# Decoder block with gated linear attention, latent attention and gated feed-forward

A Trainium2 kernel in raw Bass, and a series of changes to it. Each change is traced through the code, then its result is given.

The sync engine streams weight panels from HBM into four `raw` slots, the scalar and vector engines split each panel into a high and a low part in the two `whi`/`wlo` slots, and the tensor engine multiplies each weight block of a panel with three products. Panels are numbered across the whole kernel, so `lo_done` and `used` count finished splits and consumed panels, and each stage waits on those counts to reuse a slot. After the first norm and the latent projections, loops run over eight pairs of latent-attention heads, four gated-linear-attention heads, four merge turns, four output turns, 22 feed-forward turns and the down projection. PSUM banks receive the matmuls, and the scalar and vector engines read them out under named semaphores. A `Chain` on each of the gpsimd, scalar and vector engines makes that engine wait for its own earlier instruction where one of its results feeds the next.

## The inputs

The reference program's inputs, by name, type and shape:

~~~text
x: float32 [1, 256, 2048]
meta_tokens: float32 [16, 2048]
norm1_g: float32 [1, 2048]
w_in: float32 [1, 2048, 11344]
gla_gate_w2: float32 [1, 16, 1024]
gla_gate_b: float32 [1, 1024]
gla_onorm_g: float32 [1, 512]
w_branch_a: float32 [1, 2048, 2048]
q_a_norm_g: float32 [1, 512]
w_uq: float32 [1, 512, 3072]
kv_a_norm_g: float32 [1, 512]
w_ukv: float32 [1, 512, 4096]
q_norm_g: float32 [1, 192]
k_norm_g: float32 [1, 192]
w_branch_b: float32 [1, 2048, 2048]
w_out: float32 [1, 2048, 2048]
norm2_g: float32 [1, 2048]
w_gate_up: float32 [1, 2048, 11264]
w_down: float32 [1, 5632, 2048]
~~~

## The kernel

This version passes the check below. Parts that the changes do not touch are left out, as marked.

~~~python
from contextlib import ExitStack
import numpy as np
import concourse.bass as bass
from concourse import mybir
F32 = mybir.dt.float32
F32R = mybir.dt.float32r
I32 = mybir.dt.int32
ACT = mybir.ActivationFunctionType
ALU = mybir.AluOpType
P = 128
D = 2048
META = 16
SEQ = 256
L = META + SEQ
KT = D // P
EPS = 1e-6
GLA_HEADS, DK, DV, RANK, TAU, CHUNK = 4, 256, 512, 16, 16.0, 64
HEADS, LORA, NOPE, ROPE, DVM = 16, 512, 128, 64, 128
QK = NOPE + ROPE
LT = LORA // P
FF = 5632
FT = FF // P
NEG = -1e30
C_Q, C_K, C_V, C_R = 0, 1024, 2048, 4096
C_LR = 6144
C_CQ = C_LR + RANK
C_CKV = C_CQ + LORA
C_KR = C_CKV + LORA
C_ZA = C_KR + ROPE
C_ZB = C_ZA + D
PANEL = 2048
RAW, SPL = 4, 2
PAIRS = HEADS // 2
P_LAT = 1
P_MLA, N_MLA = P_LAT + 8, 4
P_GLA, N_GLA = P_MLA + N_MLA * PAIRS, 12
P_MRG, N_MRG = P_GLA + N_GLA * GLA_HEADS, 12
P_OUT, N_OUT = P_MRG + N_MRG * 4, 4
P_FF, N_FF = P_OUT + N_OUT * 4, 4
P_DN, N_DN = P_FF + N_FF * (FF // 256), 4
PANELS = P_DN + N_DN * (FT // 4)
G_1, G_2, G_O, G_QA, G_KVA, G_QN, G_QR, G_KN, G_KR, G_B, G_ALL = 0, 16, 32, 36, 40, 44, 45, 46, 47, 48, 56
TOK = ((0, META), (META, META + P), (META + P, L))
def wait(eng, sem, value):
    if isinstance(value, int) and value <= 0:
        return
    eng.wait_ge(sem, value)
class Chain:
    def __init__(self, eng, sem):
        self.eng, self.sem, self.total, self.base, self.k = eng, sem, 0, 0, 0
    def link(self, ins):
        self.k += 1
        ins.then_inc(self.sem, 1)
        self.eng.wait_ge(self.sem, self.base + self.k)
    def enter(self, turn, per):
        self.close()
        self.base, self.per = turn * per + self.total, per
    def leave(self, turns):
        assert self.k == self.per, (self.k, self.per)
        self.total += turns * self.per
        self.base, self.k = self.total, 0
    def close(self):
        self.total += self.k
        self.base, self.k = self.total, 0
def build(nc, x, meta, w_in, w2, w_a, w_uq, w_ukv, w_b, w_out, w_gu, w_dn, gains, consts, out):
    ctx = ExitStack()
    with ctx:
        def sem(name):
            return ctx.enter_context(nc.semaphore(name))
        BASE = 16512
        top = [0]
        def put(name, shape, dt=F32, at=None):
            size = -(-4 * int(np.prod(shape[1:])) // 32) * 32
            if at is None:
                at = top[0]
                top[0] += size
            return nc.alloc_sbuf_tensor_at(name, list(shape), dt, offset=BASE + at)
        raw = [put(f"raw{s}", [P, PANEL]) for s in range(RAW)]
        whi = [put(f"whi{s}", [P, PANEL], F32R) for s in range(SPL)]
        wlo = [put(f"wlo{s}", [P, PANEL], F32R) for s in range(SPL)]
        ident = put("ident", [P, P])
        ones = put("ones", [P, P])
        gain = put("gain", [P, G_ALL])
        tick = put("tick", [P, 1])
        after_const = top[0]
        rot2 = put("rot2", [P, P])
        halves = put("halves", [P, 2, P])
        dup = put("dup", [ROPE, 2, P])
        causal = put("causal", [P, L])
        cos2 = put("cos2", [P, L])
        sin2 = put("sin2", [P, L])
        inchunk = put("inchunk", [P, P], I32)
        keep = put("keep", [P, L])
        h_hi = put("h_hi", [P, KT, L], F32R)
        h_lo = put("h_lo", [P, KT, L], F32R)
        mixers = top[0]
# ... lines 97 to 203 left out
        psum = ctx.enter_context(nc.psum_tensor("psum", [P, 8, 512], F32))
        def pair(b, n):
            return psum[:, b:b + 2, 0:n]
# ... lines 207 to 212 left out
        def after(p0, per, i, j):
            return i * per + (p0 + j + 1)
        def raw_value(p0, per, i, j):
            p = p0 + j
            return i * (16 * per // RAW) + 16 * (p // RAW + 1)
        def slot(p0, j, n):
            return (p0 + j) % n
        UQ_PARTS = ((0, NOPE, 0), (NOPE, QK, LT * 2 * NOPE))
        def uq_part(t, a, b, at, from_raw):
            if from_raw:
                return t[:, 0:LT * 2 * QK].rearrange("p (k h c) -> p k h c", k=LT, h=2)[:, :, :, a:b]
            return t[:, at:at + LT * 2 * (b - a)].rearrange("p (k h c) -> p k h c", k=LT, h=2)
        S = {}
        def s(name):
            if name not in S:
                S[name] = sem(name)
            return S[name]
        @block.sync
        def _(sp):
            def load(p0, per, i, j, dst, src):
                if p0 + j >= RAW:
                    sp.wait_ge(lo_done, after(p0, per, i, j) - RAW)
                sp.dma_start(dst, src).then_inc(raw_in[slot(p0, j, RAW)], 16)
            def wide(p0, per, i, j, w, row0, col0):
                dst = raw[slot(p0, j, RAW)][:, :].rearrange("p (k c) -> p k c", k=8)
                src = w[row0:row0 + 8 * P, :].rearrange("(k p) c -> p k c", p=P)[:, :, bass.ds(col0, 256)]
                load(p0, per, i, j, dst, src)
            sp.dma_start(ident[:, :], consts["ident"]).then_inc(s("ident_in"), 16)
            sp.dma_start(xm[:, :], meta).then_inc(s("xm_in"), 16)
            xv = x.rearrange("o (t p) d -> p (o t) d", p=P)
            for f in range(4):
                sp.dma_start(xn[:, :, f * 512:(f + 1) * 512], xv[:, :, f * 512:(f + 1) * 512]).then_inc(s(f"xn_in{f}"), 16)
            sp.dma_start(gain[:, :], gains).then_inc(s("gain_in"), 16)
            small = raw[0][:, 0:KT * (RANK + ROPE)].rearrange("p (k c) -> p k c", k=KT)
            wk = w_in.rearrange("(k p) c -> p k c", p=P)
            sp.dma_start(small[:, :, 0:RANK], wk[:, :, C_LR:C_LR + RANK]).then_inc(s("lr_in"), 16)
            sp.dma_start(small[:, :, RANK:], wk[:, :, C_KR:C_KR + ROPE]).then_inc(raw_in[0], 16)
            for j in range(3):
                wide(P_LAT, 8, 0, j, w_in, (j % 2) * 8 * P, C_CQ + 256 * (j // 2))
            for t, name in ((rot2, "rot2"), (halves, "halves"), (dup, "dup"), (causal, "causal"), (cos2, "cos2"), (sin2, "sin2"),
                            (inchunk, "inchunk"), (keep, "keep")):
                sp.dma_start(t[:], consts[name]).then_inc(s(f"const_{name}"), 16)
            for j in range(3, 8):
                wide(P_LAT, 8, 0, j, w_in, (j % 2) * 8 * P, C_CQ + 256 * (j // 2))
            uq = w_uq.rearrange("(k p) c -> p k c", p=P)
            ukv = w_ukv.rearrange("(k p) c -> p k c", p=P)
            with sp.Fori(0, PAIRS) as i:
                uq_col, ukv_col = sp.snap(i * (2 * QK)), sp.snap(i * 512)
                load(P_MLA, N_MLA, i, 0, raw[slot(P_MLA, 0, RAW)][:, 0:LT * 2 * QK].rearrange("p (k c) -> p k c", k=LT),
                     uq[:, :, bass.ds(uq_col, 2 * QK)])
                load(P_MLA, N_MLA, i, 1, raw[slot(P_MLA, 1, RAW)][:, :].rearrange("p (k c) -> p k c", k=LT),
                     ukv[:, :, bass.ds(ukv_col, 512)])
                for kh in range(2):
                    wide(P_MLA, N_MLA, i, 2 + kh, w_in, kh * 8 * P, i * 256 + C_ZB)
            with sp.Fori(0, GLA_HEADS) as i:
                for j, col in enumerate((C_K, C_Q)):
                    for kh in range(2):
                        wide(P_GLA, N_GLA, i, 2 * j + kh, w_in, kh * 8 * P, i * DK + col)
                    if j == 0:
                        sp.wait_ge(s("om_out"), PAIRS)
                        sp.dma_start(w2h[:, :], w2[:, bass.ds(i * DK, DK)]).then_inc(s("w2_in"), 16)
                for b in range(2):
                    for kh in range(2):
                        wide(P_GLA, N_GLA, i, 4 + 2 * b + kh, w_in, kh * 8 * P, i * DV + (C_V + 256 * b))
                for b in range(2):
                    for kh in range(2):
                        wide(P_GLA, N_GLA, i, 8 + 2 * b + kh, w_in, kh * 8 * P, i * DV + (C_R + 256 * b))
            with sp.Fori(0, 4) as i:
                for b in range(2):
                    for j, (w, col) in enumerate(((w_in, C_ZA), (w_a, 0), (w_b, 0))):
                        for kh in range(2):
                            step = P >> j
                            at = (i * (512 // step) + 256 * b // step) * step + col if j else i * 512 + (col + 256 * b)
                            wide(P_MRG, N_MRG, i, 6 * b + 2 * j + kh, w, kh * 8 * P, at)
            with sp.Fori(0, 4) as i:
                for b in range(2):
                    for kh in range(2):
                        wide(P_OUT, N_OUT, i, 2 * b + kh, w_out, kh * 8 * P, i * 512 + 256 * b)
                    sp.wait_ge(used, after(P_MRG, N_MRG, 3, 11))
                    sp.wait_ge(used, after(P_OUT, N_OUT, i, 2 * b + 1) - N_OUT)
                    sp.dma_start(xs[:, b], xv[:, :, bass.ds(i * 512 + 256 * b, 256)]).then_inc(s(f"xs_in{b}"), 16)
            with sp.Fori(0, FF // 256) as i:
                for j in range(2):
                    for kh in range(2):
                        wide(P_FF, N_FF, i, 2 * j + kh, w_gu, kh * 8 * P, i * 256 + FF * j)
            dn = w_dn.rearrange("(g k p) c -> g p k c", p=P, k=4)
            with sp.Fori(0, FT // 4) as i:
                for c in range(4):
                    load(P_DN, N_DN, i, c, raw[slot(P_DN, c, RAW)][:, :].rearrange("p (k c) -> p k c", k=4),
                         dn[bass.ds(i, 1), :, :, c * 512:(c + 1) * 512].rearrange("g p k c -> p (g k) c"))
            ov = out.rearrange("o (t p) d -> p (o t) d", p=P)
            for c in range(4):
                sp.wait_ge(s("yn_done"), 2 * (c + 1))
                sp.dma_start(ov[:, :, c * 512:(c + 1) * 512], yn[:, c % 2]).then_inc(s(f"out_done{c}"), 16)
            for c in range(4):
                sp.wait_ge(s(f"out_done{c}"), 16)
        @block.gpsimd
        def _(pool):
            own = Chain(pool, pool_own)
            def mult(o, a):
                return nc.gpsimd.tensor_tensor(o, a, a, ALU.mult)
            nc.gpsimd.memset(ones[:, :], 1.0).then_inc(s("ones_set"), 1)
            pool.wait_ge(s("lat_lo"), 2)
            with pool.Fori(0, PAIRS) as i:
# ... lines 317 to 319 left out
                pool.wait_ge(s("qr_out"), i + 1)
                mult(qrsq[:, :], qr[:, :]).then_inc(s("mla_sq"), 1)
                pool.wait_ge(s("kn_out"), i + 1)
                mult(knsq[:, :, :], kn[:, :, :]).then_inc(s("mla_sq"), 1)
            with pool.Fori(0, GLA_HEADS) as i:
                pool.wait_ge(s("o_out"), i + 1)
                og = o_gla[:, bass.ds(i * 4, 4), :]
                nc.gpsimd.tensor_tensor(osq[:, :, :], og, og, ALU.mult).then_inc(s("o_sq"), 1)
            pool.wait_ge(used, after(P_MRG, N_MRG, 3, 11))
            own.link(nc.gpsimd.memset(ssum[:, :, :], 0.0))
            with pool.Fori(0, 4) as i:
# ... lines 331 to 340 left out
        def _(act):
            own = Chain(act, act_own)
            A = nc.scalar.activation
            def split(p0, per, i, j, n=PANEL, uq=False):
                if p0 + j >= PANELS and isinstance(i, int) and i == 0:
                    return
# ... lines 347 to 355 left out
                last.then_inc(hi_done, 1)
            def panel_over(p0, per, i, j, uq=False):
                split(p0, per, i, j + SPL, uq=uq)
                act.wait_ge(used, after(p0, per, i, j))
            def rstd(o, sums, n):
                own.link(A(o, sums, ACT.Ln, bias=EPS, scale=1.0 / n))
                return A(o, o, ACT.Exp, scale=-0.5)
# ... lines 363 to 376 left out
            A(lrT[:, :], psum[0:RANK, 0, 0:L], ACT.Copy).then_inc(s("lr_out"), 1)
            A(kr[:, :], psum[0:ROPE, 1, 0:L], ACT.Copy).then_inc(s("kr_out"), 1)
            for b in range(4):
                side, lo, n = (0, META, SEQ) if b < 2 else (1, 0, L)
# ... lines 381 to 383 left out
                if b % 2:
                    act.wait_ge(s("lat_sums"), side + 1)
                    rstd(rlat[:, side, lo:L], psum[:, 6 + side, 0:n], LORA).then_inc(s("rlat_done"), 1)
                    act.wait_ge(s("lat_done"), side + 1)
                    A((cq_hi if side == 0 else ckv_hi)[:, :, :], lat[:, side, :, lo:L], ACT.Copy).then_inc(s("lat_hi"), 1)
            def pt_out(i):
                act.wait_ge(s("p_turned"), i)
# ... lines 391 to 394 left out
            def om_out(i):
                act.wait_ge(s("pv_done"), i)
                dst = o_mla[:, bass.ds(i * 2 - 2, 2), :]
                A(dst, psum[:, 5, :].rearrange("p (h q) -> p h q", h=2), ACT.Copy).then_inc(s("om_out"), 1)
            def mla_turn(i, first, last):
                panel_over(P_MLA, N_MLA, i, 0)
                A(qn[:, :, :], psum[:, 0, :].rearrange("p (h q) -> p h q", h=2), ACT.Copy).then_inc(s("qn_out"), 1)
                if not first:
                    pt_out(i)
                panel_over(P_MLA, N_MLA, i, 1)
                A(qr[:, :], psum[:, 1, 0:SEQ], ACT.Copy).then_inc(s("qr_out"), 1)
                A(qrg[:, :], psum[:, 1, 0:SEQ], ACT.Copy, scale=gain[:, G_QR:G_QR + 1]).then_inc(s("qrg_out"), 1)
                A(kn[:, :, :], pair(2, L), ACT.Copy).then_inc(s("kn_out"), 1)
                if not first:
                    om_out(i)
                A(vm0[:, :, :], psum[0:META, 1, SEQ:2 * SEQ].rearrange("p (h d) -> p h d", h=2), ACT.Copy)
                A(vm[:, :, :, :].rearrange("p t h d -> p (t h d)"), psum[:, 7, :], ACT.Copy).then_inc(s("vm_out"), 1)
                panel_over(P_MLA, N_MLA, i, 2, uq=not last)
                act.wait_ge(s("norm_sums"), i + 1)
                own.link(A(rq[:, :, :], psum[:, 4, :].rearrange("p (h q) -> p h q", h=2), ACT.Ln, bias=EPS, scale=1.0 / QK))
                A(rq[:, :, :], rq[:, :, :], ACT.Exp, scale=-0.5).then_inc(s("rq_done"), 1)
                own.link(A(rk[:, :, :], pair(5, L), ACT.Ln, bias=EPS, scale=1.0 / QK))
                A(rk[:, :, :], rk[:, :, :], ACT.Exp, scale=-0.5).then_inc(s("rk_done"), 1)
                panel_over(P_MLA, N_MLA, i, 3)
                A(zb[:, bass.ds(i * 2, 2), :], pair(0, SEQ), ACT.Copy).then_inc(s("zb_out"), 1)
                act.wait_ge(s("nb_done"), i + 1)
                for h in range(2):
                    A(sc0[:, h, :], sc0[:, h, :], ACT.Exp, bias=nb[:, 2 * h:2 * h + 1], scale=QK ** -0.5,
                      accum_out=sm[:, 2 * h:2 * h + 1])
                    A(sc1[:, h, :], sc1[:, h, :], ACT.Exp, bias=nb[:, 2 * h + 1:2 * h + 2], scale=QK ** -0.5,
                      accum_out=sm[:, 2 * h + 1:2 * h + 2]).then_inc(s("p_exp"), 1)
# ... lines 426 to 435 left out
            def gla_turn(i, per):
                own.enter(i, per)
                panel_over(P_GLA, N_GLA, i, 0)
                act.wait_ge(s("logits"), i + 1)
                for dt in range(2):
                    bias = gain[:, bass.ds(i * 2 + (G_B + dt), 1)]
                    A(gx[:, dt, :], psum[:, 6 + dt, 0:L], ACT.Identity, bias=bias)
                    last = A(gl[:, dt, :], psum[:, 6 + dt, 0:L], ACT.Abs, bias=bias)
                last.then_inc(s("logits_out"), 1)
                act.wait_ge(s("logits_out"), i + 1)
                own.link(A(gl[:, :, :], gl[:, :, :], ACT.Exp, scale=-1.0))
                A(gl[:, :, :], gl[:, :, :], ACT.Ln, bias=1.0).then_inc(s("gl_done"), 1)
                panel_over(P_GLA, N_GLA, i, 1)
                act.wait_ge(s("decay"), i + 1)
                A(eb[:, :, :], gb[:, :, :], ACT.Exp, scale=1.0 / TAU)
                A(enb[:, :, :], gb[:, :, :], ACT.Exp, scale=-1.0 / TAU)
                kr3 = kf[:, :, 0:META + 3 * CHUNK]
                A(kr3, kr3, ACT.Exp, scale=1.0 / TAU).then_inc(s("decay_exp"), 1)
                for j in (2, 3, 4, 5):
                    panel_over(P_GLA, N_GLA, i, j)
                vout = nc.scalar.activation
                wait(act, s("o_added"), i)
                vout(va[:, :, 0:256], pair(0, 256), ACT.Copy)
                vout(va0[:, 0:256], psum[0:META, 4, 0:256], ACT.Copy).then_inc(s("v_out"), 1)
                act.wait_ge(s("kd_turned"), i + 1)
                A(kdn[:, 0, :], psum[:, 6, 0:DK], ACT.Copy)
                A(kdn0[:, :], psum[0:META, 6, DK:2 * DK], ACT.Copy)
                A(kdn[0:CHUNK, 1, :], psum[0:CHUNK, 7, 0:DK], ACT.Copy).then_inc(s("kdn_out"), 1)
                panel_over(P_GLA, N_GLA, i, 6)
                panel_over(P_GLA, N_GLA, i, 7)
                vout(va[:, :, 256:512], pair(2, 256), ACT.Copy)
                vout(va0[:, 256:512], psum[0:META, 5, 0:256], ACT.Copy).then_inc(s("v_out"), 1)
                panel_over(P_GLA, N_GLA, i, 8)
                panel_over(P_GLA, N_GLA, i, 9)
                wait(act, s("gated"), i)
                A(sr[:, 0:2, :], pair(0, SEQ), ACT.Silu).then_inc(s("sr_out"), 1)
                panel_over(P_GLA, N_GLA, i, 10)
                act.wait_ge(s("o_added"), i + 1)
                A(o_gla[:, bass.ds(i * 4, 4), :], psum[:, 6:8, :].rearrange("p b (v q) -> p (b v) q", q=SEQ), ACT.Copy).then_inc(s("o_out"), 1)
                panel_over(P_GLA, N_GLA, i, 11)
                A(sr[:, 2:4, :], pair(2, SEQ), ACT.Silu).then_inc(s("sr_out"), 1)
                act.wait_ge(s("o_sums"), i + 1)
                own.link(A(ro, psum[:, 4, 0:SEQ], ACT.Ln, bias=EPS, scale=1.0 / DV))
                A(ro, ro, ACT.Exp, scale=-0.5).then_inc(s("ro_done"), 1)
            pt_out(PAIRS)
            om_out(PAIRS)
# ... lines 482 to 488 left out
            with act.Fori(0, 4) as i:
                for b in range(2):
# ... lines 491 to 494 left out
                    A(sa[:, :, :], pair(0, SEQ), ACT.Sigmoid).then_inc(s("sa_done"), 1)
                    A(sb[:, :, :], zb[:, bass.ds(i * 4 + 2 * b, 2), :], ACT.Sigmoid).then_inc(s("sb_done"), 1)
                    for j in range(2, 6):
                        panel_over(P_MRG, N_MRG, i, 6 * b + j)
                    act.wait_ge(s("mf_done"), blk + 1)
                    A(m_hi[:, bass.ds(i * 4 + 2 * b, 2), :], mf[:, :, :], ACT.Copy).then_inc(s("m_hi_done"), 1)
            with act.Fori(0, 4) as i:
                for j in range(4):
# ... lines 503 to 508 left out
            with act.Fori(0, FF // 256) as i:
# ... lines 510 to 515 left out
                act.wait_ge(s("af_done"), i + 1)
                A(a_hi[:, bass.ds(i * 2, 2), :], af[:, :, :], ACT.Copy).then_inc(s("a_hi_done"), 1)
            last_turn = FT // 4 - 1
            with act.Fori(0, last_turn) as i:
# ... lines 520 to 530 left out
        def _(dve):
            own = Chain(dve, dve_own)
            V = nc.vector
            def split(p0, per, i, j, n=PANEL, uq=False):
                dve.wait_ge(hi_done, after(p0, per, i, j))
                k = slot(p0, j, SPL)
# ... lines 537 to 543 left out
                last.then_inc(lo_done, 1)
            def panel_over(p0, per, i, j, uq=False):
                split(p0, per, i, j + SPL, uq=uq)
                dve.wait_ge(used, after(p0, per, i, j))
# ... lines 548 to 567 left out
            V.tensor_tensor(krsq[:, :], kr[:, :], kr[:, :], ALU.mult).then_inc(s("kr_sq"), 1)
            V.tensor_scalar(krg[:, :], kr[:, :], gain[0:ROPE, G_KR:G_KR + 1], None, ALU.mult).then_inc(s("krg_done"), 1)
            for b in range(4):
                side, lo = (0, META) if b < 2 else (1, 0)
# ... lines 572 to 584 left out
                if b % 2:
# ... lines 586 to 593 left out
                    V.tensor_tensor(lw[:, :, :], lat[:, side, :, lo:L], hi[:, :, :].bitcast(F32),
                                    ALU.subtract).then_inc(s("lat_lo"), 1)
            def half(h):
                return slice(ROPE * h, ROPE * h + ROPE)
            def mla_turn(i, last_one):
                panel_over(P_MLA, N_MLA, i, 0)
                panel_over(P_MLA, N_MLA, i, 1)
                panel_over(P_MLA, N_MLA, i, 2, uq=not last_one)
                dve.wait_ge(s("norm_sums"), i + 1)
                dve.wait_ge(s("qrg_out"), i + 1)
                V.tensor_tensor(qc[:, :], qrg[:, :], cos2[:, META:L], ALU.mult)
                own.link(V.tensor_tensor(qsn[:, :], sin2[:, META:L], psum[:, 7, 0:SEQ], ALU.mult))
                own.link(V.tensor_tensor(qc[:, :], qc[:, :], qsn[:, :], ALU.add))
                dve.wait_ge(s("rq_done"), i + 1)
                for h in range(2):
                    V.scalar_tensor_tensor(qs[:, h, :], qn[:, h, :], gain[:, G_QN:G_QN + 1], rq[:, h, :], ALU.mult, ALU.mult)
                    V.tensor_tensor(qrs[half(h), :], qc[half(h), :], rq[half(h), h, :], ALU.mult)
                dve.wait_ge(s("rk_done"), i + 1)
                for h in range(2):
                    V.scalar_tensor_tensor(ks[:, h, :], kn[:, h, :], gain[:, G_KN:G_KN + 1], rk[:, h, :], ALU.mult, ALU.mult)
                    last = V.tensor_tensor(krs[half(h), h, :], krr[half(h), :], rk[half(h), h, :], ALU.mult)
                last.then_inc(s("qk_done"), 1)
                panel_over(P_MLA, N_MLA, i, 3)
                dve.wait_ge(s("scores"), i + 1)
                wait(dve, s("p_turned"), i)
                dve.wait_ge(s("const_causal"), 16)
                V.memset(tick[:, :], 0.0)
                for h in range(2):
                    V.tensor_tensor_reduce(out=sc0[:, h, :], in0=psum[:, 4 + h, 0:META + P], in1=causal[:, P:L], scale=1.0,
                                           scalar=-3e38, op0=ALU.add, op1=ALU.max, accum_out=mx[:, 2 * h:2 * h + 1])
                    last = V.tensor_tensor_reduce(out=sc1[:, h, :], in0=psum[:, 4 + h, META + P:META + P + L], in1=causal[:, :],
                                                  scale=1.0, scalar=-3e38, op0=ALU.add, op1=ALU.max,
                                                  accum_out=mx[:, 2 * h + 1:2 * h + 2])
                own.link(last)
                V.tensor_scalar(nb[:, :], mx[:, :], -(QK ** -0.5), None, ALU.mult).then_inc(s("nb_done"), 1)
                dve.wait_ge(s("p_exp"), 2 * i + 2)
                own.link(V.reciprocal(rs[:, :], sm[:, :]))
                for h in range(2):
                    V.tensor_scalar(sc0[:, h, :], sc0[:, h, :], rs[:, 2 * h:2 * h + 1], None, ALU.mult)
                    last = V.tensor_scalar(sc1[:, h, :], sc1[:, h, :], rs[:, 2 * h + 1:2 * h + 2], None, ALU.mult)
                last.then_inc(s("p_done"), 1)
            for h in range(2):
                V.memset(krs[half(1 - h), h, :], 0.0)
            with dve.Fori(0, PAIRS - 1) as i:
                own.enter(i, 4)
                mla_turn(i, False)
            own.leave(PAIRS - 1)
            own.enter(0, 4)
            mla_turn(PAIRS - 1, True)
            own.leave(1)
            dve.wait_ge(s("om_out"), PAIRS)
            dve.wait_ge(s("const_keep"), 16)
            own.link(V.memset(am[:, :, :], 0.0))
            def gla_turn(i):
                own.enter(i, 6)
                panel_over(P_GLA, N_GLA, i, 0)
                dve.wait_ge(s("gl_done"), i + 1)
                own.link(V.scalar_tensor_tensor(gx[:, :, :], gx[:, :, :], 0.0, gl[:, :, :], ALU.min, ALU.subtract))
                for dt in range(2):
                    last = V.tensor_tensor_scan(gb[:, dt, :], keep[:, :], gx[:, dt, :], 0.0, ALU.mult, ALU.add)
                own.link(last)
                for dt in range(2):
                    V.tensor_tensor(kf[:, dt, 0:META], gb[:, dt, META - 1:META].broadcast_to([P, META]),
                                    gb[:, dt, 0:META], ALU.subtract)
                    g3 = gb[:, dt, META:META + 3 * CHUNK].rearrange("p (c t) -> p c t", t=CHUNK)
                    last = V.tensor_tensor(kf[:, dt, META:META + 3 * CHUNK].rearrange("p (c t) -> p c t", t=CHUNK),
                                           g3[:, :, CHUNK - 1:CHUNK].broadcast_to([P, 3, CHUNK]), g3, ALU.subtract)
                last.then_inc(s("decay"), 1)
                panel_over(P_GLA, N_GLA, i, 1)
                dve.wait_ge(s("decay_exp"), i + 1)
                V.tensor_tensor(ke[:, :, :], enb[:, :, :], pair(0, L), ALU.mult)
                n = META + 3 * CHUNK
                V.tensor_tensor(kd[:, :, 0:n], kf[:, :, 0:n], pair(0, n), ALU.mult).then_inc(s("kd_done"), 1)
                panel_over(P_GLA, N_GLA, i, 2)
                panel_over(P_GLA, N_GLA, i, 3)
                V.scalar_tensor_tensor(qd[:, :, :], pair(2, SEQ), DK ** -0.5, eb[:, :, META:L], ALU.mult,
                                       ALU.mult).then_inc(s("qd_done"), 1)
                panel_over(P_GLA, N_GLA, i, 4)
                panel_over(P_GLA, N_GLA, i, 5)
                dve.wait_ge(s("a_in"), i + 1)
                dve.wait_ge(s("const_inchunk"), 16)
                V.memset(tick[:, :], 0.0)
                for c in range(2):
                    last = V.copy_predicated(am[:, c, :], inchunk[:, :], psum[:, 5, c * P:(c + 1) * P])
                last.then_inc(s("am_done"), 1)
                panel_over(P_GLA, N_GLA, i, 6)
                panel_over(P_GLA, N_GLA, i, 7)
                panel_over(P_GLA, N_GLA, i, 8)
                for c in range(4):
                    for dt in range(2):
                        n = 2 * c + dt
                        dve.wait_ge(s("ds_in"), i * 8 + (n + 1))
                        src = psum[:, (6, 7, 4, 5)[n % 4], :]
                        if c == 0:
                            ins = V.tensor_copy(st[:, 0, dt, :], src)
                        else:
                            end = META + c * CHUNK - 1
                            ins = V.scalar_tensor_tensor(st[:, c, dt, :], st[:, c - 1, dt, :], eb[:, dt, end:end + 1], src,
                                                         ALU.mult, ALU.add)
                        ins.then_inc(s("st_done"), 1)
                        dve.wait_ge(s("st_done"), i * 8 + (n + 1))
                panel_over(P_GLA, N_GLA, i, 9)
                panel_over(P_GLA, N_GLA, i, 10)
                panel_over(P_GLA, N_GLA, i, 11)
                dve.wait_ge(s("ro_done"), i + 1)
                for v in range(4):
                    ov = o_gla[:, bass.ds(i * 4 + v, 1), :].rearrange("p a q -> p (a q)")
                    own.link(V.scalar_tensor_tensor(ov, ov, gain[:, G_O + v:G_O + v + 1], ro, ALU.mult, ALU.mult))
                dve.wait_ge(s("sr_out"), i * 2 + 2)
                og = o_gla[:, bass.ds(i * 4, 4), :]
                V.tensor_tensor(og, og, sr[:, :, :], ALU.mult).then_inc(s("gated"), 1)
            with dve.Fori(0, GLA_HEADS) as i:
                gla_turn(i)
            own.leave(GLA_HEADS)
            for n, (dst, src, hi) in enumerate(((o_lo_g, o_gla, o_hi_g), (o_lo_m, o_mla, o_hi_m))):
                for q in range(4):
                    t = slice(4 * q, 4 * q + 4)
                    dve.wait_ge(s("o_hi"), 4 * n + q + 1)
                    V.tensor_tensor(dst[:, t, :], src[:, t, :], hi[:, t, :].bitcast(F32), ALU.subtract).then_inc(s("o_lo"), 1)
            with dve.Fori(0, 4) as i:
                own.enter(i, 4)
                for b in range(2):
                    blk = i * 2 + b
                    for j in range(4):
                        panel_over(P_MRG, N_MRG, i, 6 * b + j)
                    dve.wait_ge(s("sa_done"), blk + 1)
                    own.link(V.tensor_tensor(mf[:, :, :], sa[:, :, :], pair(2, SEQ), ALU.mult))
                    for j in range(4, 6):
                        panel_over(P_MRG, N_MRG, i, 6 * b + j)
                    dve.wait_ge(s("sb_done"), blk + 1)
                    own.link(V.tensor_tensor(mb[:, :, :], sb[:, :, :], pair(4, SEQ), ALU.mult))
                    V.tensor_tensor(mf[:, :, :], mf[:, :, :], mb[:, :, :], ALU.add).then_inc(s("mf_done"), 1)
                    dve.wait_ge(s("m_hi_done"), blk + 1)
                    t = bass.ds(i * 4 + 2 * b, 2)
                    V.tensor_tensor(m_lo[:, t, :], mf[:, :, :], m_hi[:, t, :].bitcast(F32), ALU.subtract).then_inc(s("merged"), 1)
            own.leave(4)
            with dve.Fori(0, 4) as i:
                for b in range(2):
                    for kh in range(2):
                        panel_over(P_OUT, N_OUT, i, 2 * b + kh)
                    V.tensor_copy(x2[:, bass.ds(i * 4 + 2 * b, 2), :], pair(2 * b, SEQ)).then_inc(s(f"x2_out{b}"), 1)
            dve.wait_ge(s("r2_done"), 1)
            for q in range(4):
                for f in range(4):
                    last = V.scalar_tensor_tensor(h2f[:, f, :], x2[:, 4 * q + f, :], gain[:, G_2 + 4 * q + f:G_2 + 4 * q + f + 1],
                                                  r2[:, :], ALU.mult, ALU.mult)
                last.then_inc(s("h2_done"), 1)
                dve.wait_ge(s("h2_hi_done"), q + 1)
                V.tensor_tensor(h2_lo[:, 4 * q:4 * q + 4, :], h2f[:, :, :],
                                h2_hi[:, 4 * q:4 * q + 4, :].bitcast(F32), ALU.subtract).then_inc(s("h2_lo_done"), 1)
                dve.wait_ge(s("h2_lo_done"), q + 1)
            with dve.Fori(0, FF // 256) as i:
                for j in range(4):
                    panel_over(P_FF, N_FF, i, j)
                dve.wait_ge(s("sg_done"), i + 1)
                wait(dve, s("a_lo_done"), i)
                V.tensor_tensor(af[:, :, :], sg[:, :, :], pair(2, SEQ), ALU.mult).then_inc(s("af_done"), 1)
                dve.wait_ge(s("a_hi_done"), i + 1)
                t = bass.ds(i * 2, 2)
                V.tensor_tensor(a_lo[:, t, :], af[:, :, :], a_hi[:, t, :].bitcast(F32), ALU.subtract).then_inc(s("a_lo_done"), 1)
            last_turn = FT // 4 - 1
            with dve.Fori(0, last_turn) as i:
                for c in range(4):
# ... lines 757 to 766 left out
        def _(pe):
            M = nc.tensor.matmul
            def three(o, a, b, start, stop, skip=False):
                M(o, a[0], b[0], start=start, stop=False, skip_group_check=skip)
                M(o, a[0], b[1], start=False, stop=False, skip_group_check=skip)
                return M(o, a[1], b[0], start=False, stop=stop, skip_group_check=skip)
            def panel(p0, per, i, j):
                pe.wait_ge(lo_done, after(p0, per, i, j))
                k = slot(p0, j, SPL)
                return whi[k], wlo[k]
            def wide(p0, per, i, j, kh, b0, src, lo=META, start=True):
                hi_lo = [w[:, :].rearrange("p (k c) -> p k c", k=8) for w in panel(p0, per, i, j)]
                n = L - lo if src is h_pair else SEQ
                for k in range(8):
                    kk = 8 * kh + k
                    rhs = [t[:, kk, lo:L] if src is h_pair else t[:, kk, :] for t in src]
                    for m in range(2):
                        lhs = [w[:, k, m * P:(m + 1) * P] for w in hi_lo]
                        last = three(psum[:, b0 + m, 0:n], lhs, rhs, start and kh == 0 and k == 0, kh == 1 and k == 7)
                last.then_inc(used, 1)
# ... lines 787 to 789 left out
            def x_sum(f):
                pe.wait_ge(s("x_sq"), f + 1)
                return M(psum[:, 4, 0:L], ones[:, :], xsq[:, f, :], start=f == 0, stop=f == KT - 1)
# ... lines 793 to 816 left out
            def lat_sum(side):
                lo = META if side == 0 else 0
                pe.wait_ge(s("lat_sq"), 2 * side + 2)
                for k in range(LT):
                    last = M(psum[:, 6 + side, 0:L - lo], ones[:, :], latsq[:, side, k, lo:L], start=k == 0, stop=k == LT - 1)
                last.then_inc(s("lat_sums"), 1)
            for b in range(4):
# ... lines 824 to 827 left out
                for kh in range(2):
                    wide(P_LAT, 8, 0, 2 * b + kh, kh, 2 * (b % 2), h_pair, META if b < 2 else 0)
                    if b == 0 and kh == 0:
                        pe.wait_ge(s("krg_done"), 1)
                        pe.wait_ge(s("const_dup"), 16)
                        M(psum[:, 4, 0:L], dup[:, 0, :], krg[:, :], start=True, stop=True)
                        M(psum[:, 5, 0:L], dup[:, 1, :], krg[:, :], start=True, stop=True).then_inc(s("kr_dup"), 1)
                    if b == 2 and kh == 0:
                        lat_sum(0)
            lat_sum(1)
            def mla_norms(i):
                pe.wait_ge(s("mla_sq"), 3 * i + 3)
                for h in range(2):
                    o = psum[:, 4, h * SEQ:(h + 1) * SEQ]
                    M(o, ones[:, :], qnsq[:, h, :], start=True, stop=False)
                    M(o, halves[:, h, :], qrsq[:, :], start=False, stop=True)
                    o = psum[:, 5 + h, 0:L]
                    M(o, ones[:, :], knsq[:, h, :], start=True, stop=False)
                    M(o, ones[0:ROPE, :], krsq[:, :], start=False, stop=True)
                pe.wait_ge(s("vm_out"), i + 1)
                M(psum[:, 7, 0:SEQ], rot2[:, :], qrg[:, :], start=True, stop=True).then_inc(s("norm_sums"), 1)
            def mla_scores(i):
                pe.wait_ge(s("qk_done"), i + 1)
                for h in range(2):
                    for t, (c0, n) in enumerate(((0, META + P), (META + P, L))):
                        o = psum[:, 4 + h, c0:c0 + n]
                        q = slice(t * P, (t + 1) * P)
                        M(o, qs[:, h, q], ks[:, h, 0:n], start=True, stop=False)
                        last = M(o, qrs[:, q], krs[:, h, 0:n], start=False, stop=True)
                last.then_inc(s("scores"), 1)
            def mla_turn_p(i):
                T = nc.tensor.transpose
                pe.wait_ge(s("p_done"), i)
                for h in range(2):
                    for t, sc in enumerate((sc0, sc1)):
                        q = slice(t * P, (t + 1) * P)
                        T(psum[0:META, 6 + h, q], sc[:, h, 0:META], ident[:, :])
                        T(psum[:, 6 + h, SEQ + t * P:SEQ + (t + 1) * P], sc[:, h, META:META + P], ident[:, :])
                    last = T(psum[:, 4, h * P:(h + 1) * P], sc1[:, h, META + P:L], ident[:, :])
                last.then_inc(s("p_turned"), 1)
            def mla_pv(i):
                pe.wait_ge(s("pt_out"), i)
                for h in range(2):
                    o = psum[:, 5, h * SEQ:(h + 1) * SEQ]
                    M(o, vm0[:, h, :], pt0[:, h, :], start=True, stop=False)
                    M(o, vm[:, 0, h, :], pt1[:, h, :], start=False, stop=False)
                    last = M(o[:, P:SEQ], vm[:, 1, h, :], pt2[:, h, :], start=False, stop=True)
                last.then_inc(s("pv_done"), 1)
            def mla_turn(i, first):
                hi_lo = panel(P_MLA, N_MLA, i, 0)
                nope = [uq_part(w, *UQ_PARTS[0], False) for w in hi_lo]
                rope = [w[:, LT * 2 * NOPE:LT * 2 * QK].rearrange("p (k c) -> p k c", k=LT) for w in hi_lo]
                if first:
                    pe.wait_ge(s("lat_lo"), 1)
                    pe.wait_ge(s("lat_out"), 4)
                else:
                    pe.wait_ge(s("zb_out"), i)
                c_q = (cq_hi, cq_lo)
                for h in range(2):
                    for k in range(LT):
                        three(psum[:, 0, h * SEQ:(h + 1) * SEQ], [w[:, k, h, :] for w in nope], [t[:, k, :] for t in c_q],
                              k == 0, k == LT - 1)
                for k in range(LT):
                    last = three(psum[:, 1, 0:SEQ], [w[:, k, :] for w in rope], [t[:, k, :] for t in c_q],
                                 k == 0, k == LT - 1)
                last.then_inc(used, 1)
                if not first:
                    mla_turn_p(i)
                hi_lo = [w[:, :].rearrange("p (k h c) -> p k h c", k=LT, h=2) for w in panel(P_MLA, N_MLA, i, 1)]
                if first:
                    pe.wait_ge(s("lat_lo"), 2)
                for h in range(2):
                    for k in range(LT):
                        three(psum[:, 2 + h, 0:L], [w[:, k, h, 0:NOPE] for w in hi_lo], [ckv_hi[:, k, :], ckv_lo[:, k, :]],
                              k == 0, k == LT - 1)
                if not first:
                    pe.wait_ge(s("pt_out"), i)
                for t, (a, b) in enumerate(TOK):
                    o = psum[0:META, 1, SEQ:2 * SEQ] if t == 0 else psum[:, 7, (t - 1) * SEQ:t * SEQ]
                    o = o.rearrange("p (h d) -> p h d", h=2)
                    for k in range(LT):
                        last = three(o, [ckv_hi[:, k, a:b], ckv_lo[:, k, a:b]], [w[:, k, :, NOPE:] for w in hi_lo],
                                     k == 0, k == LT - 1)
                last.then_inc(used, 1)
                if not first:
                    mla_pv(i)
                pe.wait_ge(s("vm_out"), i + 1)
                wide(P_MLA, N_MLA, i, 2, 0, 0, h_pair)
                if not first:
                    pe.wait_ge(s("om_out"), i)
                mla_norms(i)
                wide(P_MLA, N_MLA, i, 3, 1, 0, h_pair)
                mla_scores(i)
# ... lines 921 to 936 left out
            def gla_turn(i):
                G = (P_GLA, N_GLA, i)
# ... lines 939 to 942 left out
                for dt in range(2):
                    last = M(psum[:, 6 + dt, 0:L], w2h[:, dt * P:(dt + 1) * P], lrT[:, :], start=True, stop=True)
                last.then_inc(s("logits"), 1)
                wide(*G, 1, 1, 0, h_pair, 0)
                wide(*G, 2, 0, 2, h_pair)
# ... lines 948 to 952 left out
                T = nc.tensor.transpose
# ... lines 954 to 1012 left out
            def merge_turn(i, first):
                for b in range(2):
                    G = (P_MRG, N_MRG, i)
# ... lines 1016 to 1049 left out
            pe.wait_ge(s("x2_sum"), 1)
            M(psum[:, 4, 0:SEQ], ones[:, :], ssum[:, 0, :], start=True, stop=True).then_inc(s("x2_sums"), 1)
            pe.wait_ge(s("h2_lo_done"), 4)
            with pe.Fori(0, FF // 256) as i:
                wait(pe, s("sg_done"), i)
# ... lines 1055 to 1087 left out
def tables():
# ... lines 1089 to 1098 left out
    ang = np.tile(np.arange(L, dtype=f32)[None, :] * inv[:, None], (4, 1))
# ... lines 1100 to 1102 left out
    return {
# ... lines 1104 to 1106 left out
        "dup": np.stack([np.tile(eye, (1, 2)), np.tile(swap, (1, 2))], 1),
# ... lines 1108 to 1113 left out
def kernel(x, meta_tokens, norm1_g, w_in, gla_gate_w2, gla_gate_b, gla_onorm_g, w_branch_a, q_a_norm_g, w_uq,
# ... lines 1115 to 1117 left out
    def columns(g):
        return np.asarray(g).reshape(-1, P).T
# ... lines 1120 to 1132 left out
    ap = {n: nc.dram_tensor(n, a.shape, mybir.dt.from_np(a.dtype), kind="ExternalInput").ap() for n, a in arrays.items()}
    out = nc.dram_tensor("out", (1, SEQ, D), F32, kind="ExternalOutput").ap()
    def two_d(n):
        a = ap[f"in_{n}"]
        return a.rearrange("o k c -> (o k) c")
# ... lines 1138 to 1143 left out
~~~

## The check

Each version is built for the chip and then run in the instruction-level simulator with its race detector on. The run must end, and the outputs must be finite and agree with the reference within bounds. A version can fail by a data race (a PSUM bank conflict among them), a semaphore race, a deadlock, NaN or inf, wrong values, a read of memory that it has not written, or a refusal by the build. The simulator fills memory that was never written with NaN and refuses most reads of bytes that still belong to an earlier tile.

## Change 1, to the kernel above

~~~diff
--- before.py
+++ after.py
@@ -81,7 +81,6 @@
         ident = put("ident", [P, P])
         ones = put("ones", [P, P])
         gain = put("gain", [P, G_ALL])
-        tick = put("tick", [P, 1])
         after_const = top[0]
         rot2 = put("rot2", [P, P])
         halves = put("halves", [P, 2, P])
@@ -257,11 +256,10 @@
             uq = w_uq.rearrange("(k p) c -> p k c", p=P)
             ukv = w_ukv.rearrange("(k p) c -> p k c", p=P)
             with sp.Fori(0, PAIRS) as i:
-                uq_col, ukv_col = sp.snap(i * (2 * QK)), sp.snap(i * 512)
                 load(P_MLA, N_MLA, i, 0, raw[slot(P_MLA, 0, RAW)][:, 0:LT * 2 * QK].rearrange("p (k c) -> p k c", k=LT),
-                     uq[:, :, bass.ds(uq_col, 2 * QK)])
+                     uq[:, :, bass.ds(i * (2 * QK), 2 * QK)])
                 load(P_MLA, N_MLA, i, 1, raw[slot(P_MLA, 1, RAW)][:, :].rearrange("p (k c) -> p k c", k=LT),
-                     ukv[:, :, bass.ds(ukv_col, 512)])
+                     ukv[:, :, bass.ds(i * 512, 512)])
                 for kh in range(2):
                     wide(P_MLA, N_MLA, i, 2 + kh, w_in, kh * 8 * P, i * 256 + C_ZB)
             with sp.Fori(0, GLA_HEADS) as i:
@@ -269,6 +267,7 @@
                     for kh in range(2):
                         wide(P_GLA, N_GLA, i, 2 * j + kh, w_in, kh * 8 * P, i * DK + col)
                     if j == 0:
+                        sp.wait_ge(s("logits"), i)
                         sp.wait_ge(s("om_out"), PAIRS)
                         sp.dma_start(w2h[:, :], w2[:, bass.ds(i * DK, DK)]).then_inc(s("w2_in"), 16)
                 for b in range(2):
@@ -281,9 +280,7 @@
                 for b in range(2):
                     for j, (w, col) in enumerate(((w_in, C_ZA), (w_a, 0), (w_b, 0))):
                         for kh in range(2):
-                            step = P >> j
-                            at = (i * (512 // step) + 256 * b // step) * step + col if j else i * 512 + (col + 256 * b)
-                            wide(P_MRG, N_MRG, i, 6 * b + 2 * j + kh, w, kh * 8 * P, at)
+                            wide(P_MRG, N_MRG, i, 6 * b + 2 * j + kh, w, kh * 8 * P, i * 512 + (col + 256 * b))
             with sp.Fori(0, 4) as i:
                 for b in range(2):
                     for kh in range(2):
@@ -617,7 +614,6 @@
                 dve.wait_ge(s("scores"), i + 1)
                 wait(dve, s("p_turned"), i)
                 dve.wait_ge(s("const_causal"), 16)
-                V.memset(tick[:, :], 0.0)
                 for h in range(2):
                     V.tensor_tensor_reduce(out=sc0[:, h, :], in0=psum[:, 4 + h, 0:META + P], in1=causal[:, P:L], scale=1.0,
                                            scalar=-3e38, op0=ALU.add, op1=ALU.max, accum_out=mx[:, 2 * h:2 * h + 1])
@@ -672,7 +668,6 @@
                 panel_over(P_GLA, N_GLA, i, 5)
                 dve.wait_ge(s("a_in"), i + 1)
                 dve.wait_ge(s("const_inchunk"), 16)
-                V.memset(tick[:, :], 0.0)
                 for c in range(2):
                     last = V.copy_predicated(am[:, c, :], inchunk[:, :], psum[:, 5, c * P:(c + 1) * P])
                 last.then_inc(s("am_done"), 1)
~~~

The change removes `tick` and its two memsets, passes `uq` and `ukv` offsets directly instead of through `sp.snap`, adds a `logits` wait before the `w2h` load, and simplifies the merge-panel column expression. Two things are to be checked: whether the `logits` wait at `i` can always be met by work already supplied, and whether each rewritten offset expression selects the same weight columns as before.

`P_GLA` is 41, so panel `j` of turn `i` has count 12i + 42 + j. The increment that brings `logits` to `i` is on turn i − 1's `last.then_inc(s("logits"), 1)`, which the tensor engine issues before `wide(*G, 1, 1, 0, h_pair, 0)`. By its wait in turn `i`, the sync engine has issued every load of turn i − 1 and panels 0 and 1 of turn `i`. Panel 1 itself needed `lo_done` at 12i + 39. The vector engine reaches that count only after seeing `used` at 12i + 36, past panel 1 of turn i − 1 at 12i + 31. The wait is therefore met on arrival, and turn 0 asks for 0.

`sp.snap(i * (2 * QK))` and `i * (2 * QK)` are both 384i, and the second offset is 512i either way. In the merge loads `j` = 0 already used the kept formula. For `j` = 1, `step` is 64 and the old value is (8i + 4b) · 64. For `j` = 2 it is (16i + 8b) · 32. Both equal 512i + 256b with `col` 0, so every load keeps its columns. No printed instruction reads `tick`.

Verdict: it passes the check.

Result: the version passed the check.

## Change 2, on top of change 1

~~~diff
--- before.py
+++ after.py
@@ -81,6 +81,7 @@
         ident = put("ident", [P, P])
         ones = put("ones", [P, P])
         gain = put("gain", [P, G_ALL])
+        tick = put("tick", [P, 1])
         after_const = top[0]
         rot2 = put("rot2", [P, P])
         halves = put("halves", [P, 2, P])
@@ -267,7 +268,6 @@
                     for kh in range(2):
                         wide(P_GLA, N_GLA, i, 2 * j + kh, w_in, kh * 8 * P, i * DK + col)
                     if j == 0:
-                        sp.wait_ge(s("logits"), i)
                         sp.wait_ge(s("om_out"), PAIRS)
                         sp.dma_start(w2h[:, :], w2[:, bass.ds(i * DK, DK)]).then_inc(s("w2_in"), 16)
                 for b in range(2):
@@ -614,6 +614,7 @@
                 dve.wait_ge(s("scores"), i + 1)
                 wait(dve, s("p_turned"), i)
                 dve.wait_ge(s("const_causal"), 16)
+                V.memset(tick[:, :], 0.0)
                 for h in range(2):
                     V.tensor_tensor_reduce(out=sc0[:, h, :], in0=psum[:, 4 + h, 0:META + P], in1=causal[:, P:L], scale=1.0,
                                            scalar=-3e38, op0=ALU.add, op1=ALU.max, accum_out=mx[:, 2 * h:2 * h + 1])
~~~

The change restores `tick` and its memset before the score reductions in `mla_turn`, and removes the `logits` wait before the `w2h` load. Two things are to be checked: whether the remaining waits keep the `w2h` load behind the previous turn's matmuls that read `w2h`, and whether the `tick` memset writes only bytes that no other buffer uses.

In turn `i` the `w2h` transfer follows the two `C_K` loads. The second of them, panel 1, waits in `load` for `lo_done` at 12i + 43 − 4 = 12i + 39, which is the split of panel 9 of turn i − 1. The vector engine issues that split in `panel_over(P_GLA, N_GLA, i, 7)`, after `panel_over(P_GLA, N_GLA, i, 6)` has waited for `used` at 12i + 36.

Panel 1 of turn i − 1 supplies count 12i + 31 of `used`, and its `wide(*G, 1, 1, 0, h_pair, 0)` comes after both matmuls that read `w2h`. The Trainium skill, page "TensorE: Matmul & The Clock Gate", states that matmuls complete in program order. Both reads have finished when the transfer is issued.

`raw`, `whi` and `wlo` take 8 × 8192 bytes, `ident` and `ones` 1024, `gain` 224, so `top[0]` is 66784 when `tick` is placed. `put` rounds its 4 bytes to 32, and `after_const` becomes 66816, where `rot2` starts. The memset writes 4 bytes inside that gap, and no printed instruction reads them.

Verdict: it passes the check.

Result: the version passed the check.

## Change 3, on top of change 1

~~~diff
--- before.py
+++ after.py
@@ -638,6 +638,7 @@
             mla_turn(PAIRS - 1, True)
             own.leave(1)
             dve.wait_ge(s("om_out"), PAIRS)
+            dve.wait_ge(s("const_inchunk"), 16)
             dve.wait_ge(s("const_keep"), 16)
             own.link(V.memset(am[:, :, :], 0.0))
             def gla_turn(i):
@@ -667,7 +668,6 @@
                 panel_over(P_GLA, N_GLA, i, 4)
                 panel_over(P_GLA, N_GLA, i, 5)
                 dve.wait_ge(s("a_in"), i + 1)
-                dve.wait_ge(s("const_inchunk"), 16)
                 for c in range(2):
                     last = V.copy_predicated(am[:, c, :], inchunk[:, :], psum[:, 5, c * P:(c + 1) * P])
                 last.then_inc(s("am_done"), 1)
@@ -693,7 +693,7 @@
                 dve.wait_ge(s("ro_done"), i + 1)
                 for v in range(4):
                     ov = o_gla[:, bass.ds(i * 4 + v, 1), :].rearrange("p a q -> p (a q)")
-                    own.link(V.scalar_tensor_tensor(ov, ov, gain[:, G_O + v:G_O + v + 1], ro, ALU.mult, ALU.mult))
+                    own.link(V.scalar_tensor_tensor(ov, ov, gain[:, G_O + v:G_O + v + 1], ro[:, :], ALU.mult, ALU.mult))
                 dve.wait_ge(s("sr_out"), i * 2 + 2)
                 og = o_gla[:, bass.ds(i * 4, 4), :]
                 V.tensor_tensor(og, og, sr[:, :, :], ALU.mult).then_inc(s("gated"), 1)
~~~

The change moves the `const_inchunk` wait from inside `gla_turn` to before the loop, and passes `ro[:, :]` instead of `ro` to the output normalisation. Two things are to be checked: whether one wait before the loop orders the `inchunk` load before every turn's `copy_predicated`, and whether `ro[:, :]` names the same elements in the same shape as `ro`.

`inchunk` is filled by a single `sp.dma_start(t[:], consts[name])`, outside every `Fori`, which adds 16 to `const_inchunk`. No printed line writes `inchunk` again or lowers the count. Ahead of it in the sync queue are panels 1 to 3, and `load` waits only when `p0 + j >= RAW`, with `RAW` 4, so the transfer depends on no later work. The vector engine passes `dve.wait_ge(s("const_inchunk"), 16)` before `with dve.Fori(0, GLA_HEADS) as i:`, and the 4 × 2 `copy_predicated` instructions come later in the same queue. One wait covers them all, and `a_in` at i + 1 still guards the PSUM operand in each turn.

The scalar engine fills `ro` from `psum[:, 4, 0:SEQ]`, 128 partitions by 256 columns. The normalisation pairs it with `ov`, one tile flattened by "p a q -> p (a q)", also 128 by 256. Two full slices in `ro[:, :]` keep both axes whole, so start, steps and counts stay. `ro_done` at i + 1 still stands in front, and the turn still makes the 2 + 4 links that `own.enter(i, 6)` expects.

Verdict: it passes the check.

Result: the version passed the check.

## Change 4, to the kernel above

This one passes the check and is taken as given; later changes start from it.

~~~diff
--- before.py
+++ after.py
@@ -81,7 +81,6 @@
         ident = put("ident", [P, P])
         ones = put("ones", [P, P])
         gain = put("gain", [P, G_ALL])
-        tick = put("tick", [P, 1])
         after_const = top[0]
         rot2 = put("rot2", [P, P])
         halves = put("halves", [P, 2, P])
@@ -617,7 +616,6 @@
                 dve.wait_ge(s("scores"), i + 1)
                 wait(dve, s("p_turned"), i)
                 dve.wait_ge(s("const_causal"), 16)
-                V.memset(tick[:, :], 0.0)
                 for h in range(2):
                     V.tensor_tensor_reduce(out=sc0[:, h, :], in0=psum[:, 4 + h, 0:META + P], in1=causal[:, P:L], scale=1.0,
                                            scalar=-3e38, op0=ALU.add, op1=ALU.max, accum_out=mx[:, 2 * h:2 * h + 1])
@@ -672,7 +670,6 @@
                 panel_over(P_GLA, N_GLA, i, 5)
                 dve.wait_ge(s("a_in"), i + 1)
                 dve.wait_ge(s("const_inchunk"), 16)
-                V.memset(tick[:, :], 0.0)
                 for c in range(2):
                     last = V.copy_predicated(am[:, c, :], inchunk[:, :], psum[:, 5, c * P:(c + 1) * P])
                 last.then_inc(s("am_done"), 1)
~~~

## Change 5, on top of change 4

~~~diff
--- before.py
+++ after.py
@@ -268,6 +268,7 @@
                     for kh in range(2):
                         wide(P_GLA, N_GLA, i, 2 * j + kh, w_in, kh * 8 * P, i * DK + col)
                     if j == 0:
+                        sp.wait_ge(s("logits"), i)
                         sp.wait_ge(s("om_out"), PAIRS)
                         sp.dma_start(w2h[:, :], w2[:, bass.ds(i * DK, DK)]).then_inc(s("w2_in"), 16)
                 for b in range(2):
@@ -280,9 +281,7 @@
                 for b in range(2):
                     for j, (w, col) in enumerate(((w_in, C_ZA), (w_a, 0), (w_b, 0))):
                         for kh in range(2):
-                            step = P >> j
-                            at = (i * (512 // step) + 256 * b // step) * step + col if j else i * 512 + (col + 256 * b)
-                            wide(P_MRG, N_MRG, i, 6 * b + 2 * j + kh, w, kh * 8 * P, at)
+                            wide(P_MRG, N_MRG, i, 6 * b + 2 * j + kh, w, kh * 8 * P, i * 512 + (col + 256 * b))
             with sp.Fori(0, 4) as i:
                 for b in range(2):
                     for kh in range(2):
~~~

The change adds a `logits` wait before the `w2h` load and replaces the stepped column expression of the merge-panel loads with `i * 512 + (col + 256 * b)`. Two things are to be checked: whether `logits` can reach `i` without any load queued behind that wait, and whether the new expression gives the same columns of `w_in`, `w_a` and `w_b`.

The tensor engine raises `logits` once per turn, on the second matmul reading `w2h` and `lrT`, ahead of `wide(*G, 1, 1, 0, h_pair, 0)`. Count `i` thus belongs to turn i − 1. When the sync engine reaches the wait in turn `i`, it has issued the twelve panels and the `w2h` piece of turn i − 1 and panels 0 and 1 of turn `i`. The new `w2h` piece, panels 2 onward and all later transfers stand behind it. Panel 1 was let through by `lo_done` at 12i + 39, and the vector engine gets there only after `used` has shown 12i + 36. Panel 1 of turn i − 1 is count 12i + 31, so the `logits` matmuls before it are done. Turn 0 waits for 0. No circle forms.

For `w_in`, `j` is 0 and the old line already gave `i * 512 + (col + 256 * b)`. For `w_a`, `step` is 64 and the old value (8i + 4b) · 64. For `w_b`, `step` is 32 and the old value (16i + 8b) · 32. With `col` 0 both are 512i + 256b. At `i` = 3 and `b` = 1 every form adds 1792, and 256 columns follow.

Verdict: it passes the check.

Result: the version passed the check.
